# A change to a kernel

A Trainium2 kernel in Tile for eight cores. Each change is traced through the code before it is run; then its result is given, and at the end why.

## The inputs

From the reference program:

~~~python
D_MODEL = 1024
BATCH = 1
SEQ = 1024
DEPTH = 1
N_META = 16
GRID_W = 64
HEAD_DIM = 64
BLOCK = 128
A_HEADS = 4
B_HEADS = 8
NA_ROWS_MAX = 8
NA_COLS = 16
C_HEADS = 8
C_KV_HEADS = 2
WINDOW = 128
T5_BUCKETS = 32
T5_MAX_DIST = 128
D_FF = 2816
N_BRANCH = 3
BRANCH_W = 512
A_COLS = 3 * A_HEADS * 2 * HEAD_DIM
B_COLS = 3 * B_HEADS * HEAD_DIM
C_COLS = (C_HEADS + 2 * C_KV_HEADS) * HEAD_DIM
IN_COLS = A_COLS + B_COLS + C_COLS
EPS = 1e-6
NEG = -1e30
kernel_name = "hybrid_gated_diff_natten_swa_encoder"
_drawn_inputs = setup_float32
def setup_float32(seed: int = 0) -> dict:
    key = jax.random.key(0)
    ks = jax.random.split(key, 24)
    f32 = jnp.float32
    D = D_MODEL
    def nrm(k, shape, scale):
        return jax.random.normal(k, shape, f32) * scale
    def gain(k, shape):
        return 1.0 + 0.05 * jax.random.normal(k, shape, f32)
    return {
        "x": nrm(ks[0], (BATCH, SEQ, D), 1.0),
        "meta_tokens": nrm(ks[1], (N_META, D), 1.0),
        "t5_table": nrm(ks[2], (T5_BUCKETS, A_HEADS + C_HEADS), 0.5),
        "norm_ffn1": gain(ks[3], (DEPTH, D)),
        "w_ffn1_in": nrm(ks[4], (DEPTH, D, 2 * D_FF), D ** -0.5),
        "w_ffn1_out": nrm(ks[5], (DEPTH, D_FF, D), D_FF ** -0.5),
        "norm_mix": gain(ks[6], (DEPTH, D)),
        "w_in": nrm(ks[7], (DEPTH, D, IN_COLS), D ** -0.5),
        "lambda_q1": nrm(ks[8], (DEPTH, HEAD_DIM), 0.1),
        "lambda_k1": nrm(ks[9], (DEPTH, HEAD_DIM), 0.1),
        "lambda_q2": nrm(ks[10], (DEPTH, HEAD_DIM), 0.1),
        "lambda_k2": nrm(ks[11], (DEPTH, HEAD_DIM), 0.1),
        "subln_gain": gain(ks[12], (DEPTH, 2 * HEAD_DIM)),
        "natten_rpb": nrm(ks[13], (DEPTH, B_HEADS, 2 * NA_ROWS_MAX - 1, 2 * NA_COLS - 1), 0.5),
        "sink_logits": nrm(ks[14], (DEPTH, C_HEADS), 0.5),
        "w_branch": nrm(ks[15], (DEPTH, N_BRANCH, BRANCH_W, D), BRANCH_W ** -0.5),
        "w_gate": nrm(ks[16], (DEPTH, N_BRANCH, D, D), D ** -0.5),
        "w_out": nrm(ks[17], (DEPTH, D, D), D ** -0.5),
        "norm_ffn2": gain(ks[18], (DEPTH, D)),
        "w_ffn2_in": nrm(ks[19], (DEPTH, D, 2 * D_FF), D ** -0.5),
        "w_ffn2_out": nrm(ks[20], (DEPTH, D_FF, D), D_FF ** -0.5),
        "final_norm": gain(ks[21], (D,)),
    }
def setup_float32(seed=0):
    import zlib
    import numpy as np
    out = dict(_drawn_inputs(seed))
    spreads = {}
    factors = {'lambda_k1': 8.0,
     'lambda_q2': 8.0,
     'subln_gain': 3.041,
     'sink_logits': 72.43,
     'norm_ffn2': 3.164}
    for name, (base, spread) in spreads.items():
        noise = np.random.default_rng([zlib.crc32(name.encode()), seed]).standard_normal(out[name].shape)
        drawn = base * np.exp(spread * noise) if base else spread * noise
        out[name] = __import__('jax').numpy.asarray(drawn.astype(out[name].dtype))
    for name, factor in factors.items():
        out[name] = (out[name] * factor).astype(out[name].dtype)
    return out
def setup_inputs():
    return {k: jnp.asarray(v).astype(jnp.bfloat16) for k, v in setup_float32(0).items()}
~~~

## The kernel

This version passes the check below. Parts that the changes do not touch are left out, as marked.

~~~python
import math
import numpy as np
import ml_dtypes
import concourse.bass as bass
import concourse.libnrt as L
from concourse import mybir
from concourse.libnrt import PhysicalAddress
from concourse.alu_op_type import AluOpType as ALU
ACT = mybir.ActivationFunctionType
BF = mybir.dt.bfloat16
F32 = mybir.dt.float32
GR = [list(range(8))]
EPS = 1e-6
# ... lines 14 to 16 left out
def input_shard_spec():
    ab = ("core_a", "core_b")
    return {
        "x": (None, ab, None),
        "meta_tokens": (ab, None),
# ... lines 22 to 79 left out
HALVES = ((0, 132), (132, 128))
WCH = (256, 384, 384, 384)
def kernel(tc, ins, outs):
# ... lines 83 to 86 left out
    V, A, PE, G, S = nc.vector, nc.scalar, nc.tensor, nc.gpsimd, nc.sync
# ... lines 88 to 100 left out
    def sync_dep(d, on, why):
        tc.add_manual_dep(d.ins, on.ins.name, mybir.DependencyInfo(mybir.DependencyClass.Sync, mybir.DependencyReason.DATA), reason=why)
    def load(out, in_, depth=3, after=None):
        d = S.dma_start(out=out, in_=in_)
        if after is not None:
            sync_dep(d, after, "behind an exchange")
        if len(last_loads) >= depth:
            tc.add_manual_dep(d.ins, last_loads[-depth].ins.name,
                              mybir.DependencyInfo(mybir.DependencyClass.Sync, mybir.DependencyReason.DATA),
                              reason="bounded load queue")
        last_loads.append(d)
        return d
    with ExitStack() as es:
        es.enter_context(tc.manual_schedule())
        pool = es.enter_context(tc.sbuf_pool(name="sb", bufs=1))
        rot = es.enter_context(tc.sbuf_pool(name="rot", bufs=2))
        psA = es.enter_context(tc.psum_pool(name="psA", bufs=1))
        SPB = 3
        NB = dict(mm=1, s=3, pt=2, o=1, am=1)
        cyc = ["mm", "s", "pt", "am", "s", "o", "s", "pt"]
        ctr = [0]
        def mm(name="mm", tag=None, shape=(128, 512), dt=F32):
            if tag is None:
                tag = cyc[ctr[0] % 8]
                ctr[0] += 1
            return psA.tile(list(shape), dt, name=name, tag=tag, bufs=NB[tag])
        def mmb(name, tag=None):
            return mm(name, tag, (128, 8, 128), BF)
        xt = [pool.tile([128, 1024], BF, name=f"xt{t}", tag=f"xt{t}") for t in range(2)]
        xm = rot.tile([4, 1024], BF, name="xm", tag="sqx")
        idr = pool.tile([128, 256], BF, name="idr")
        ident = idr[:, 0:128]
        rev = idr[:, 128:256]
        nrow = pool.tile([24, 128], BF, name="nrow")
        zb = pool.tile([128, 512], BF, name="zb", tag="bB0")
        G.memset(zb[:], 0.0)
        zs = pool.tile([128, 1], F32, name="zs")
        A.activation(zs[:], zb[:, 0:1], ACT.Square)
        S.dma_start(out=xt[0][:], in_=ins["x"][0, 0:128, :])
        S.dma_start(out=xt[1][:], in_=ins["x"][0, 128:256, :])
        S.dma_start(out=idr[:], in_=c_id[:, :])
        S.dma_start(out=xm[:], in_=ins["meta_tokens"][:, :])
        for i, n in enumerate(("norm_ffn1", "norm_mix", "norm_ffn2")):
            A.dma_start(out=nrow[8 * i:8 * i + 8, :], in_=ins[n][0, :].rearrange("(k d) -> k d", d=128))
        wsrc = [zb[:, 0:128], zb[:]]
        def warm(n, w=512, tag="o"):
            if not n:
                return
            pw = mm("pw", tag)
            for _ in range(n):
                PE.matmul(pw[:, 0:w], lhsT=wsrc[0], rhs=wsrc[1][:, 0:w], start=True, stop=True)
        warm(11)
        wch = [pool.tile([128, 8, 2, w], BF, name=f"wi1_{i}", tag=f"wc{i}") for i, w in enumerate(WCH)]
        def load_wi(tiles, w, mid=None, only=(0, 1, 2, 3)):
            c0 = 0
            for i, n in enumerate(WCH):
                for h in range(2 if i in only else 0):
                    load(tiles[i][:, :, h, :],
                         w[0, :, bass.ds(p * 1408 + (2816 * h + c0), n)].rearrange("(kt k) c -> k kt c", k=128))
                c0 += n
                if mid is not None and i == 0:
                    mid()
        onehot = rot.tile([32, 2208], BF, name="onehot", tag="spA", bufs=SPB)
        t5 = pool.tile([32, 6], BF, name="t5")
        identf = pool.tile([128, 128], F32, name="identf")
        lamt = rot.tile([128, 4, 64], BF, name="lamt", tag="PA", bufs=4)
        subg = rot.tile([128, 128], BF, name="subg", tag="PA", bufs=4)
        sinkb = pool.tile([128, 4], BF, name="sinkb")
        vecB = rot.tile([4, 2208], BF, name="vecB", tag="spA", bufs=SPB)
        G.memset(vecB[:], 0.0)
        def mid():
            S.dma_start(out=onehot[:], in_=c_oh[:, :])
            S.dma_start(out=t5[:, 0:2], in_=ins["t5_table"][:, bass.ds(2 * p, 2)])
            S.dma_start(out=t5[:, 2:6], in_=ins["t5_table"][:, bass.ds(4 + 4 * p, 4)])
            S.dma_start(out=vecB[0:4, 689:689 + 960].rearrange("o (r c) -> o r c", c=64)[:, :, 0:31], in_=ins["natten_rpb"][0, :, :, :])
        load_wi(wch, ins["w_ffn1_in"], mid)
        ones = pool.tile([128, 1], BF, name="ones")
        V.memset(ones[:], 1.0)
        onesf = pool.tile([128, 128], F32, name="onesf")
        V.memset(onesf[:], 1.0)
        mh2 = pool.tile([128, 2], F32, name="mh")
        mh = mh2[:, 0:1]
        V.memset(mh2[:], -0.5)
        r1 = [pool.tile([128, 8, w], BF, name=f"r1_{i}") for i, (_, w) in enumerate(HALVES)]
        r4 = [r[:].rearrange("p k w -> p (k w)")[:, 0:1024].rearrange("p (k w) -> p k w", w=128) for r in r1]
        kva = pool.tile([128, 8, 512], BF, name="kva")
        kvb = pool.tile([128, 6, 512], BF, name="kvb")
        kvc = pool.tile([128, 4, 192], BF, name="kvc")
        met = pool.tile([128, 4, 40], BF, name="met")
        yP = [pool.tile([128, 6, 128], BF, name=f"yP{t}") for t in range(2)]
        kvb_f = kvb[:].rearrange("p s c -> p (s c)")
        r5 = [kvb_f[:, t * 1024:(t + 1) * 1024] for t in range(2)]
        gd = nc.dram_tensor("gd", [128, 4, 1024], BF)
        gat = [gd[:, :, :], kva[:].rearrange("p s c -> p (s c)").rearrange("p (g c) -> p g c", g=4)]
        G.memset(kvb[:, 0, :], 0.0)
        G.memset(kvb[:, 5, :], 0.0)
        rdy = pool.tile([128, 16], BF, name="rdy")
        kdm = pool.tile([128, 4, 8], BF, name="kdm")
        shared = [t[:] for t in (*r1, kva, kvb, kvc, met, *yP, rdy, kdm)] + [gd[:, :, :]]
        cc = es.enter_context(tc.collective(replica_groups=GR, shared_outs=shared, sems=24))
        sem = list(cc.sems)
        def send(plan):
            for arm in tc.SwitchCoreId([POOL], n=128):
                me = arm.logical % 8
                for dst, src, r, sm, mask in plan(me):
                    a = _peer(arm, r)
                    cc.remote_dma(dst, src, remote_sem=sm, pid=a.pnc, routing_id=a.rid, dma_engine_mask=mask)
        def rstd_col(ss, n, scale, tag):
            t = rot.tile([128, 2], F32, name=f"rc_{tag}", tag="rc", bufs=4)
            V.tensor_scalar(t[0:n, 0:1], ss, scale, EPS, op0=ALU.mult, op1=ALU.add)
            G.tensor_tensor(t[0:n, 1:2], t[0:n, 0:1], mh[0:n, :], op=ALU.pow)
            return t[0:n, 1:2]
        hT = pool.tile([128, 8, 260], F32, name="hT")
        gains = pool.tile([128, 24], F32, name="gains")
        pg = mm("pg", None, (128, 1024), BF)
        PE.transpose(pg[:, 0:24], nrow[:], ident[0:24, 0:24])
        xT = pool.tile([128, 8, 260], BF, name="xT", tag="xT")
        xn = pool.tile([128, 8, 260], BF, name="xn1", tag="xn")
        toks = [(xt[0], 128, 0), (xt[1], 128, 132), (xm, 4, 128)]
        xsq = pool.tile([128, 6], F32, name="xsq")
        xrs = pool.tile([128, 6], F32, name="xrs")
        for i, (xx, n, c0) in enumerate(toks):
            sq = rot.tile([128, 1024], BF, name=f"sq{i}", tag="sqx")
            if i == 1:
                V.tensor_tensor_reduce(sq[0:n, :], xx[:], xx[:], 1.0, 0.0, ALU.mult, ALU.add, xsq[0:n, i:i + 1])
            else:
                A.activation(sq[0:n, :], xx[:], ACT.Square, accum_out=xsq[0:n, i:i + 1])
        for n, a, b in ((128, 0, 2), (4, 2, 3)):
            V.tensor_scalar(xsq[0:n, 3 + a:3 + b], xsq[0:n, a:b], 1.0 / 1024, EPS, op0=ALU.mult, op1=ALU.add)
            G.tensor_tensor(xrs[0:n, a:b], xsq[0:n, 3 + a:3 + b], mh2[0:n, 0:b - a], op=ALU.pow)
        rss = [xrs[0:n, i:i + 1] for i, (xx, n, c0) in enumerate(toks)]
        V.tensor_copy(gains[:], pg[:, 0:24])
        pns = []
        for i, (xx, n, c0) in enumerate(toks):
            xs = rot.tile([128, 1024], BF, name=f"xs{i}", tag="PA", bufs=4)
            V.tensor_scalar(xs[0:n, :], xx[:], rss[i], None, op0=ALU.mult)
            pn = mmb(f"pn{i}", ["s", "s", "mm"][i])
            for k in range(8):
                PE.transpose(pn[:, k, 0:n], xs[0:n, k * 128:(k + 1) * 128], ident[0:n, 0:n])
            pns.append(pn)
        for k0, k1 in ((0, 3), (3, 6)):
            for i, (xx, n, c0) in enumerate(toks):
                kk = k1 if i < 2 else k1 + k0 // 3 * 2
                V.tensor_tensor(xn[:, k0:kk, c0:c0 + n], pns[i][:, k0:kk, 0:n],
                                gains[:, k0:kk].unsqueeze(2).broadcast_to([128, kk - k0, n]), op=ALU.mult)
        for k in (6, 7):
            for i, (xx, n, c0) in enumerate(toks[:2]):
                A.activation(xn[:, k, c0:c0 + n], pns[i][:, k, 0:n], ACT.Copy, scale=gains[:, k:k + 1])
        V.tensor_copy(identf[:], ident)
        def raw_T():
            for i, (xx, n, c0) in enumerate(toks):
                pr = mmb(f"pr{i}")
                for k in range(8):
                    PE.transpose(pr[:, k, 0:n], xx[:, k * 128:(k + 1) * 128], ident[0:n, 0:n])
                A.copy(xT[:, :, c0:c0 + n], pr[:, :, 0:n])
        vec5 = rot.tile([6, 2208], BF, name="vec5", tag="spA", bufs=SPB)
        def t5_mm():
            for c in range(0, 2208, 512):
                n = min(512, 2208 - c)
                pt = mm("pt5")
                PE.matmul(pt[0:6, 0:n], lhsT=t5[:], rhs=onehot[:, c:c + n], start=True, stop=True)
                A.copy(vec5[:, c:c + n], pt[0:6, 0:n])
        mK = [rot.tile([128, 1024], BF, name=f"mK{t}", tag="PA", bufs=4) for t in range(2)]
        for t in range(2):
            load(mK[t][:], c_mk[bass.ds(2 * g + t, 1), :, :].rearrange("t q c -> (t q) c"))
        for i, n in enumerate(("lambda_q1", "lambda_k1", "lambda_q2", "lambda_k2")):
            G.dma_start(out=lamt[:, i, :], in_=ins[n][0, :].partition_broadcast(128))
        G.dma_start(out=subg[:], in_=ins["subln_gain"][0, :].partition_broadcast(128))
        G.dma_start(out=sinkb[:], in_=ins["sink_logits"][0, :].partition_broadcast(128))
        wo1 = pool.tile([128, 11, 1024], BF, name="wo1", tag="wo")
        for j0, j1 in ((0, 3), (3, 6), (6, 9), (9, 11)):
            load(wo1[:, j0:j1, :], ins["w_ffn1_out"][0, j0 * 128:j1 * 128, :].rearrange("(j k) c -> k j c", k=128))
        def ffn_in(wt, xv, n, hid, tag, hooks={}, tags=None):
            jt = 0
            nt = [0]
            def bank(name):
                nt[0] += 1
                return mm(name, tags[nt[0] - 1] if tags and nt[0] <= len(tags) else None)
            first = [(bank(f"pg_{tag}"), bank(f"pu_{tag}")) for _ in range(2 if n == 128 else 0)]
            for k in range(8 if first else 0):
                for j in range(2):
                    for h in range(2):
                        PE.matmul(first[j][h][:, 0:n], lhsT=wt[0][:, k, h, j * 128:(j + 1) * 128], rhs=xv(k),
                                  start=(k == 0), stop=(k == 7))
            for ci, w in enumerate(WCH):
                for j in range(w // 128):
                    if first:
                        pgt, put = first.pop(0)
                    else:
                        pgt = bank(f"pg_{tag}")
                        put = bank(f"pu_{tag}")
                        for h, pt in ((0, pgt), (1, put)):
                            for k in range(8):
                                PE.matmul(pt[:, 0:n], lhsT=wt[ci][:, k, h, j * 128:(j + 1) * 128], rhs=xv(k),
                                          start=(k == 0), stop=(k == 7))
                    th = rot.tile([128, 260], F32, name=f"th_{tag}", tag="th")
                    A.activation(th[:, 0:n], pgt[:, 0:n], ACT.Tanh, scale=0.5)
                    gg = rot.tile([128, 260], F32, name=f"gg_{tag}", tag="gg")
                    V.scalar_tensor_tensor(gg[:, 0:n], in0=th[:, 0:n], scalar=1.0, in1=pgt[:, 0:n], op0=ALU.add, op1=ALU.mult)
                    V.tensor_tensor(hid[:, jt, 0:n], gg[:, 0:n], put[:, 0:n], op=ALU.mult)
# ... lines 301 to 304 left out
        ffn_in(wch, lambda k: xn[:, k, :], 260, hid, "f1", {1: raw_T, 3: t5_mm})
        S.dma_start(out=scrA[:, 0:1295], in_=vec5[0:2, bass.ds(881 - 256 * g, 1295)])
        S.dma_start(out=scrM[:, :], in_=vec5[2:6, bass.ds(881 - 256 * g, 272)])
        S.dma_start(out=scrC[:, :], in_=vec5[2:6, 896:1408])
        g0 = (3 - g) // 3
        g3 = g // 3
        S.dma_start(out=scrB[:, :], in_=vecB[:, bass.ds(769 + g0 * 128 - g3 * 128, 768)])
        def win(off, n):
            return ins["w_in"][0, :, bass.ds(off, n)].rearrange("(kt k) c -> k kt c", k=128)
# ... lines 314 to 323 left out
        def wq_loads(after):
            for i, o in enumerate((0, 1536, 3072)):
# ... lines 326 to 335 left out
        def bias_b(t):
            V.tensor_tensor(bB[t][:, :, 16:656], bB[1][:, :, 16:656], mK[t][:, 0:640].unsqueeze(1).broadcast_to([128, 4, 640]), op=ALU.add)
            V.memset(bB[t][:, :, 0:16], 0.0)
        def bias_c(t):
            V.tensor_tensor(bC[t][:, :, 16:400], bC[1][:, :, 16:400], mK[t][:, 640:1024].unsqueeze(1).broadcast_to([128, 4, 384]), op=ALU.add)
# ... lines 341 to 344 left out
        sdv = [pool.tile([128, 8, w], BF, name=f"sdv{hf}", tag=f"sdv{hf}") for hf, (c0, w) in enumerate(HALVES)]
        def ffn1_out(hf, d2):
            c0, w = HALVES[hf]
            po = mm("po")
            pv = po[:, 0:2 * w].rearrange("p (a b) -> p a b", b=w)
            for a in range(2):
                dt = d2 * 2 + a
                for j in range(11):
                    PE.matmul(pv[:, a, :], lhsT=wo1[:, j, dt * 128:(dt + 1) * 128], rhs=hid[:, j, c0:c0 + w],
                              start=(j == 0), stop=(j == 10))
            A.mul(sdv[hf][:, d2 * 2:d2 * 2 + 2, :], pv, 0.25)
            V.scalar_tensor_tensor(hT[:, d2 * 2:d2 * 2 + 2, c0:c0 + w], in0=pv, scalar=0.25,
                                   in1=xT[:, d2 * 2:d2 * 2 + 2, c0:c0 + w], op0=ALU.mult, op1=ALU.add)
# ... lines 358 to 360 left out
        def recv_add(c0, w, rbuf, sems, pc, sq, hg=None, gi=None):
            sl = slice(pc * 4, pc * 4 + 4)
            cc.wait_inc(sems[pc], 16, acquire=[rbuf[:, sl, :]])
            d = V.tensor_tensor(hT[:, sl, c0:c0 + w], hT[:, sl, c0:c0 + w], rbuf[:, sl, :], op=ALU.add)
            A.activation(sq[:, sl, 0:w], hT[:, sl, c0:c0 + w], ACT.Square)
            if hg is not None:
                gained(hg, c0, w, pc, gi)
            return d
        def gained(hg, c0, w, pc, gi):
            sl = slice(pc * 4, pc * 4 + 4)
            V.tensor_tensor(hg[:, sl, 0:w], hT[:, sl, c0:c0 + w],
                            gains[:, gi * 8 + pc * 4:gi * 8 + pc * 4 + 4].unsqueeze(2).broadcast_to([128, 4, w]), op=ALU.mult)
        def hg_tile(tag):
            return rot.tile([128, 8, 132], F32, name=f"hg_{tag}", tag="spA", bufs=SPB)
        def sq_tile(tag):
            return rot.tile([128, 8, 132], BF, name=f"sqT_{tag}", tag="sqx")
        def rms_sum(sq, w, tag):
            ps = mm(f"rs_{tag}")
            for col, o in enumerate((0, 4) if w > 128 else (0,)):
                for k in range(8):
                    PE.matmul(ps[:, col:col + 1], lhsT=sq[:, k, o:o + 128], rhs=ones[:], start=(k == 0), stop=(k == 7))
            return ps
        def rms_r(ps, w, tag):
            nc_ = 2 if w > 128 else 1
            rc = rot.tile([128, 4], F32, name=f"rc_{tag}", tag="rc", bufs=4)
            V.tensor_scalar(rc[:, 0:nc_], ps[:, 0:nc_], 1.0 / 1024, EPS, op0=ALU.mult, op1=ALU.add)
            G.tensor_tensor(rc[:, 2:2 + nc_], rc[:, 0:nc_], mh2[:, 0:nc_], op=ALU.pow)
            return rc
        def rms_d(rc, w, tag):
            dg = rot.tile([128, 132], F32, name=f"dg_{tag}", tag="dg", bufs=2)
            V.tensor_scalar(dg[:, 0:128], identf[:], rc[:, 2:3], None, op0=ALU.mult)
            if w > 128:
                V.tensor_scalar(dg[:, 128:132], identf[:, 124:128], rc[:, 3:4], None, op0=ALU.mult)
# ... lines 394 to 396 left out
        def rms_b(dg, hg, w, out, tag):
            pb = mm(f"rb_{tag}")
            PE.matmul(pb[:, 0:w], lhsT=onesf[:], rhs=dg[:, 0:w], start=True, stop=True)
            for k0, k1 in ((0, 1), (1, 3), (3, 8)):
                V.tensor_tensor(out[:, k0:k1, 0:w], hg[:, k0:k1, 0:w], pb[:, 0:w].unsqueeze(1).broadcast_to([128, k1 - k0, w]), op=ALU.mult)
# ... lines 402 to 415 left out
        xnT = [pool.tile([128, 8, w], BF, name=f"xnT{i}", tag=f"xnT{i}") for i, (_, w) in enumerate(HALVES)]
# ... lines 417 to 421 left out
        def wg_loads():
            for b in range(3):
                for q in range(2):
                    load(wg[:, b, q * 4:q * 4 + 4, :], ins["w_gate"][0, b, q * 512:(q + 1) * 512, :].rearrange("(kt k) c -> k kt c", k=128), 2)
        wq_loads(e1a)
        wg_loads()
        QT = pool.tile([128, 6, 2, 128], BF, name="QT", tag="xn")
# ... lines 429 to 432 left out
        for gg_ in range(4):
            for s, T in enumerate(_slot_tiles(gg_)):
                if T is not None:
                    dests.setdefault(T, []).append((gg_, s))
        s_kva = [sem[19], sem[20]]
        def kv_send(t, part):
            for arm in tc.SwitchCoreId([POOL], n=128):
# ... lines 440 to 447 left out
                def piece(src, ds):
                    for lst, nr in ((near, True), (far, False)):
                        d = [x for x, n_ in ds if n_ == nr]
                        if d:
                            lst.append(([src], d))
                if part == "a":
                    piece(kvS[t][:, 0:512], [dst(h2, kva[:, T, :]) for h2 in range(4)])
                else:
                    piece(kvS[t][:, 512:1024], [dst(h, kvb[:, sl, :]) for h, sl in dests[T]])
# ... lines 457 to 469 left out
        def k_evac(t, w, i, pk):
            dst = kvc[:, 1 + t, 0:128] if i == 4 else kvS[t][:, i * 128 + 256 * (i // 2):(i + 1) * 128 + 256 * (i // 2)]
            (A.copy if i % 2 else V.tensor_copy)(dst, pk[:, 0:128])
            if w > 128:
                V.tensor_copy(metS[:, i, :], pk[:, 128:132])
        def qkv_k(t, X, w, tiles=(0, 1, 2, 3, 4)):
            pks = {i: mm("pk") for i in tiles}
# ... lines 477 to 481 left out
        def qkv_vbc(t, X, w):
            pv1 = mm("pv1")
# ... lines 484 to 487 left out
        def qkv_va(t, X, w):
            pv2 = mm("pv2")
            for k in range(8):
                PE.matmul(pv2[:, 0:256], lhsT=X[:, k, 0:128], rhs=wv[:, k, 128:384], start=(k == 0), stop=(k == 7))
            A.copy(kvS[t][:, 256:512], pv2[:, 0:256])
        def qkv_vm(X):
            pvm = mm("pvm")
# ... lines 495 to 501 left out
        def qkv_q(t, X, i):
            pq = mm("pq")
            for k in range(8):
                PE.matmul(pq[:, 0:128], lhsT=wq[:, k, i * 128:(i + 1) * 128], rhs=X[:, k, 0:128], start=(k == 0), stop=(k == 7))
            if i % 2:
                A.mul(QT[:, i, t, ::-1], pq[:, 0:128], 0.125)
            else:
                V.tensor_scalar(QT[:, i, t, ::-1], pq[:, 0:128], 0.125, None, op0=ALU.mult)
# ... lines 510 to 514 left out
        def lambdas():
            for i in range(2):
                V.tensor_tensor_reduce(ltmp[:], lamt[:, 2 * i, :], lamt[:, 2 * i + 1, :], 1.0, 0.0, ALU.mult, ALU.add, lsm[:, i:i + 1])
            A.activation(lsm[:, 2:4], lsm[:, 0:2], ACT.Exp)
            V.tensor_tensor(lsm[:, 4:5], lsm[:, 3:4], lsm[:, 2:3], op=ALU.subtract)
            V.tensor_scalar(lsm[:, 5:6], lsm[:, 4:5], -0.2, None, op0=ALU.add)
            V.tensor_scalar(nsink[:], sinkb[:], -1.0, None, op0=ALU.mult)
            V.tensor_scalar(subg8[:], subg[:], 0.8, None, op0=ALU.mult)
# ... lines 523 to 529 left out
        X0, X1 = xnT
# ... lines 531 to 542 left out
        rms_b(rm1, hg1, 128, X1, "m1")
# ... lines 544 to 546 left out
        qkv_k(1, X1, 128, (2, 3, 4))
        qkv_vbc(1, X1, 128)
        kv_send(1, "bc")
        bias_c(0)
        qkv_k(1, X1, 128, (0, 1))
        qkv_va(1, X1, 128)
        kv_send(1, "a")
        lambdas()
        cc.wait_inc(s_kv[0], 32, acquire=[kvb[:], kvc[:, 0, :], kvc[:, 3, :], met[:], kdm[:]])
        meta_kv()
        qkv_q(1, X1, 0)
        qkv_q(1, X1, 1)
        bias_b(1)
        bias_c(1)
        for i in range(2, 6):
            qkv_q(1, X1, i)
        pvt = mm("pvt", "pt", (128, 1024), BF)
        for i in range(5):
            n = 128 if i < 4 else 64
            PE.transpose(pvt[0:16, i * 128:i * 128 + n], metc[0:n, 5 + i, :], ident[0:n, 0:n])
# ... lines 567 to 569 left out
        wsrc[:] = [ident, xnT[0][:].rearrange("p k w -> p (k w)")[:, 0:512]]
        gth = pool.tile([128, 4, 2, 3, 128], BF, name="gth")
        gps = {}
        def gate(t, dt, b, tag="mm"):
            if b == 0:
                gps[0] = mm("pgate", tag)
# ... lines 576 to 579 left out
            def f():
                if b == 2:
                    A.activation(gth[:, dt, t, :, :].rearrange("p b q -> p (b q)"), pgt[:, 0:384], ACT.Tanh, scale=0.5)
            return f
        gates = [(t, dt, b) for t in range(2) for dt in range(4) for b in range(3)]
        for i in range(6):
            gate(*gates.pop(0), ["mm", "o"][i // 3])()
        kvw = cc.wait_inc(s_kv[1], 32, acquire=[kvb[:], kvc[:, 0, :], kvc[:, 3, :], met[:], kdm[:]])
# ... lines 588 to 590 left out
        for b in range(3):
            load(wbr[:, b, 0:2, :], ins["w_branch"][0, b, bass.ds(p * 256, 256), :].rearrange("(kt k) c -> k kt c", k=128))
            load(wbr[:, b, 2:4, :], ins["w_branch"][0, b, bass.ds(256 - p * 256, 256), :].rearrange("(kt k) c -> k kt c", k=128))
        wout = pool.tile([128, 4, 1024], BF, name="wout")
        for q in range(2):
            load(wout[:, q * 2:q * 2 + 2, :], ins["w_out"][0, q * 256:(q + 1) * 256, :].rearrange("(kt k) c -> k kt c", k=128))
        wch2 = [pool.tile([128, 8, 2, w], BF, name=f"wi2_{i}", tag=f"wc{i}") for i, w in enumerate(WCH)]
        load_wi(wch2, ins["w_ffn2_in"], None, (0, 1, 2))
        wo2 = pool.tile([128, 11, 1024], BF, name="wo2", tag="wo")
        for j0, j1 in ((0, 3), (3, 6), (6, 9), (9, 11)):
            load(wo2[:, j0:j1, :], ins["w_ffn2_out"][0, j0 * 128:j1 * 128, :].rearrange("(j k) c -> k j c", k=128))
        load_wi(wch2, ins["w_ffn2_in"], None, (3,))
        yTt = pool.tile([128, 2, 6, 128], BF, name="yTt", tag="xT")
# ... lines 604 to 610 left out
        def sp_tile(j, m, w):
            if m and j % 2:
                return pool.tile([128, w], F32, name=f"sp{j}", tag="hid")
            return rot.tile([128, w], F32, name="spA", tag="spA", bufs=SPB)
        def y_of(t):
            if "y" not in st[t]:
                st[t]["y"] = rot.tile([128, 768], BF, name=f"y{t}", tag="y", bufs=1)
            return st[t]["y"]
        def a_sx(t, h, j):
            d = st[t]
            if h == 0:
                d["smA"] = rot.tile([128, 16], F32, name="smA", tag="smA")
                d["rA"] = rot.tile([128, 8], F32, name="rA", tag="rA")
                d["am"] = mm("am", "am")
            nm = rot.tile([128, 8], F32, name="nmA", tag="nmA", bufs=3)
# ... lines 626 to 628 left out
            d["sp", "A", h] = sp
            sm = {}
            def S_(c, m):
                sm[c, m] = mm("sA", "s")
                PE.matmul(sm[c, m][:], lhsT=qs[m], rhs=kva[64 * m:64 * m + 64, c * 4:c * 4 + 4, h * 128:(h + 1) * 128], start=True, stop=True)
            def X_(c, m):
                V.tensor_tensor_reduce(sp[m][:, 16 + c * 512:16 + (c + 1) * 512], sm[c, m][:], bA[t][:, h, 16 + c * 512:16 + (c + 1) * 512],
                                       -1.0, nm[:, 4 * m + c:4 * m + c + 1], ALU.add, ALU.min, nm[:, 4 * m + c + 1:4 * m + c + 2])
# ... lines 637 to 641 left out
            for m in range(2):
                V.tensor_tensor_reduce(sp[m][:, 0:16], mt[:, 16 * m:16 * m + 16], bA[t][:, h, 0:16], -1.0,
                                       1e30, ALU.add, ALU.min, nm[:, 4 * m:4 * m + 1])
# ... lines 645 to 648 left out
        def a_e(t, h, j):
            d = st[t]
            sp, nm = d["sp", "A", h], d["nm", h]
            d["P", "A", h] = []
            for m in range(2):
                P = rot.tile([128, 1040], BF, name="PA", tag="PA", bufs=4)
                A.activation(P[:], sp[m][:], ACT.Exp, scale=-1.0, bias=nm[:, 4 * m + 2:4 * m + 3], accum_out=d["smA"][:, 8 * h + m:8 * h + m + 1])
                d["P", "A", h].append(P)
        def a_d(t, h, j):
# ... lines 658 to 660 left out
            dg = [rot.tile([128, 128], BF, name=f"dgA{m}", tag=f"dgA{m}") for m in range(2)]
            V.tensor_scalar(dg[0][:], ident, sums[:, 2:3], None, op0=ALU.mult)
            V.tensor_scalar(dg[1][:], ident, sums[:, 3:4], neglam, op0=ALU.mult, op1=ALU.mult)
            d["dg", h] = dg
        def a_t(t, h, j):
            d = st[t]
            Ps, dg = d["P", "A", h], d["dg", h]
            d["pp", h] = []
            for c in range(2):
                pp = mm("pta", "pt")
                d["pp", h].append(pp)
# ... lines 672 to 678 left out
        def a_v(t, h, j):
            d = st[t]
            PT = rot.tile([128, 9, 128], BF, name="PTA", tag="PTA")
            for c in range(2):
                A.copy(PT[:, 4 * c:4 * c + 4, :], d["pp", h][c][:].rearrange("p (a b) -> p a b", b=128))
            A.copy(PT[:, 8, :], d["am"][:, 64:192])
            d["PT", "A", h] = PT
        def a_o(t, h, j):
# ... lines 687 to 689 left out
            PT = d["PT", "A", h]
            for b in range(8):
                PE.matmul(po, lhsT=PT[:, b, :], rhs=kva[:, b, 256 + h * 128:256 + (h + 1) * 128], start=(b == 0), stop=False)
            PE.matmul(po, lhsT=PT[:, 8, :], rhs=vm[:, h * 128:(h + 1) * 128], start=False, stop=True)
            if h == 1:
                oc = rot.tile([128, 2, 128], F32, name="oc", tag="th")
                rA = d["rA"]
                def f1():
                    (A.copy if t else V.tensor_copy)(oc[:].rearrange("p a b -> p (a b)"), oA)
                    for hh in range(2):
                        os_ = rot.tile([128, 128], F32, name="osq", tag="osq", bufs=1)
                        A.activation(os_[:], oc[:, hh, :], ACT.Square, accum_out=rA[:, hh:hh + 1])
                def f2():
                    V.tensor_scalar(rA[:, 2:4], rA[:, 0:2], 1.0 / 128, EPS, op0=ALU.mult, op1=ALU.add)
                    G.tensor_tensor(rA[:, 4:6], rA[:, 2:4], mh2[:], op=ALU.pow)
                def f3():
                    y = y_of(t)
                    for hh in range(2):
                        V.scalar_tensor_tensor(y[:, hh * 128:(hh + 1) * 128], in0=oc[:, hh, :], scalar=rA[:, 4 + hh:5 + hh], in1=subg8[:], op0=ALU.mult, op1=ALU.mult)
                pre0[j + 4].append(f1)
                pre[j + 5].append(f2)
                pre[j + 6].append(f3)
        def b_sx(t, h, j):
            d = st[t]
            if h == 0:
                d["sB"] = rot.tile([128, 16], F32, name="sB", tag="sB")
            sB = d["sB"]
            ko = (h // 2) * 128
            sp = [sp_tile(j, m, 656) for m in range(2)]
            d["sp", "B", h] = sp
            q = [QT[64 * m:64 * m + 64, 2 + h // 2, t, :] for m in range(2)]
            p1 = [mm("sB1", "s") for m in range(2)]
            for m in range(2):
                PE.matmul(p1[m][:, 0:16], lhsT=q[m], rhs=metc[64 * m:64 * m + 64, 2 + h // 2, :], start=True, stop=True)
            for m in range(2):
                PE.matmul(p1[m][:, 16:400], lhsT=q[m], rhs=kvb[64 * m:64 * m + 64, t:t + 3, ko:ko + 128], start=True, stop=True)
            def X1(m):
                c = 2 * (h + m)
                V.tensor_tensor_reduce(sp[m][:, 0:400], p1[m][:, 0:400], bB[t][:, h + m, 0:400], -1.0, 1e30, ALU.add, ALU.min, sB[:, c:c + 1])
            p2 = mm("sB2", "s")
            def S2(m):
                PE.matmul(p2[:, 256 * m:256 * m + 256], lhsT=q[m], rhs=kvb[64 * m:64 * m + 64, t + 3:t + 5, ko:ko + 128], start=True, stop=True)
            def X2(m):
                c = 2 * (h + m)
                V.tensor_tensor_reduce(sp[m][:, 400:656], p2[:, 256 * m:256 * m + 256], bB[t][:, h + m, 400:656], -1.0, sB[:, c:c + 1], ALU.add, ALU.min, sB[:, c + 1:c + 2])
            S2(0)
            X1(0)
            X2(0)
            X1(1)
            return lambda: (S2(1), X2(1))
        def b_e(t, h, j):
            d = st[t]
            sB = d["sB"]
            d["P", "B", h] = []
            for m in range(2):
                hh = h + m
                P = rot.tile([128, 656], BF, name="PB", tag="PA", bufs=4)
                A.activation(P[:], d["sp", "B", h][m][:], ACT.Exp, scale=-1.0, bias=sB[:, 2 * hh + 1:2 * hh + 2], accum_out=sB[:, 8 + hh:9 + hh])
                d["P", "B", h].append(P)
        def b_t(t, h, j):
            d = st[t]
            d["ps", "B", h] = []
            for P in d["P", "B", h]:
                ps = mmb("ptp", "pt")
                for i in range(5):
                    PE.transpose(ps[:, i, :], P[:, 16 + i * 128:16 + (i + 1) * 128], ident)
                PE.transpose(ps[:, 5, :], P[:, 0:128], ident)
                d["ps", "B", h].append(ps)
        def b_v(t, h, j):
            d = st[t]
            d["PT", "B", h] = []
            for m, ps in enumerate(d["ps", "B", h]):
                PT = rot.tile([128, 6, 128], BF, name="PT", tag="PT", bufs=3)
                eng = V.tensor_copy if m and not (t and h) else A.copy
                eng(PT[:], ps[:, 0:6, :])
                d["PT", "B", h].append(PT)
        def b_o(t, h, j):
            d = st[t]
            sB = d["sB"]
            if h == 0:
                d["oB"] = mm("oB", "o")
            poB = d["oB"]
            for m in range(2):
                PT = d["PT", "B", h][m]
                hh = h + m
                for b in range(5):
                    PE.matmul(poB[:, hh * 64:(hh + 1) * 64], lhsT=PT[:, b, :], rhs=kvb[:, t + b, 256 + hh * 64:256 + (hh + 1) * 64], start=(b == 0), stop=False)
                PE.matmul(poB[:, hh * 64:(hh + 1) * 64], lhsT=PT[:, 5, :], rhs=vm[:, 256 + hh * 64:256 + (hh + 1) * 64], start=False, stop=True)
            if h == 2:
                def f():
                    V.reciprocal(sB[:, 12:16], sB[:, 8:12])
                    V.tensor_tensor(y_of(t)[:, 256:512].rearrange("p (h e) -> p h e", e=64), poB[:, 0:256].rearrange("p (h e) -> p h e", e=64),
                                    sB[:, 12:16].unsqueeze(2).broadcast_to([128, 4, 64]), op=ALU.mult)
                pre[j + 4].append(f)
        def c_sx(t, h, j):
            d = st[t]
            if h == 0:
                d["sC"] = rot.tile([128, 24], F32, name="sC", tag="sC")
# ... lines 788 to 791 left out
            p1 = [mm("sC1", "s") for m in range(2)]
# ... lines 793 to 796 left out
            for m in range(2):
                hh = h + m
                V.tensor_tensor_reduce(sp[m][:], p1[m][:, 0:400], bC[t][:, hh, :], -1.0, nsink[:, hh:hh + 1], ALU.add, ALU.min, sC[:, hh:hh + 1])
            if h == 2:
                def f1():
                    V.tensor_tensor(sC[:, 8:12], sC[:, 0:4], nsink[:], op=ALU.subtract)
                    A.activation(sC[:, 12:16], sC[:, 8:12], ACT.Exp)
                def f2():
                    V.tensor_tensor(sC[:, 16:20], sC[:, 12:16], sC[:, 4:8], op=ALU.add)
                    V.reciprocal(sC[:, 20:24], sC[:, 16:20])
                def f3():
                    V.tensor_tensor(y_of(t)[:, 512:768].rearrange("p (h e) -> p h e", e=64), d["oC"][:, 0:256].rearrange("p (h e) -> p h e", e=64),
                                    sC[:, 20:24].unsqueeze(2).broadcast_to([128, 4, 64]), op=ALU.mult)
                def f4():
                    d["pyt"] = mmb("pyt", "mm")
                    for i in range(6):
                        PE.transpose(d["pyt"][:, i, :], y_of(t)[:, i * 128:(i + 1) * 128], rev)
                def f5():
                    (A.copy if t else V.tensor_copy)(yT[t], d["pyt"][:, 0:6, :])
                    send(lambda me, t=t: [(yP[t][:], yT[t], me ^ 1, s_e3[t], 0xFFFF)])
                pre[j + 2].append(f1)
                pre[j + 3].append(f2)
                pre0[j + 4].append(f3)
                jl = max(i for i, u in enumerate(units) if u[1] == t)
                post[jl + 4].append(f4)
                pre0[jl + 5].append(f5)
        def c_e(t, h, j):
# ... lines 824 to 826 left out
            for m in range(2):
                hh = h + m
                P = rot.tile([128, 400], BF, name="PC", tag="PA", bufs=4)
                A.activation(P[:], d["sp", "C", h][m][:], ACT.Exp, scale=-1.0, bias=sC[:, hh:hh + 1], accum_out=sC[:, 4 + hh:5 + hh])
                d["P", "C", h].append(P)
        def c_t(t, h, j):
            d = st[t]
            ps = mmb("ptp", "pt")
            for m, P in enumerate(d["P", "C", h]):
                for i in range(3):
                    PE.transpose(ps[:, 3 * m + i, :], P[:, 16 + i * 128:16 + (i + 1) * 128], ident)
                PE.transpose(ps[:, 6 + m, :], P[:, 0:128], ident)
            d["ps", "C", h] = ps
        def c_v(t, h, j):
            d = st[t]
            ps = d["ps", "C", h]
            PT = rot.tile([128, 9, 128], BF, name="PTC", tag="PTA")
            (A.copy if t else V.tensor_copy)(PT[:, 0:8, :], ps[:])
            d["PT", "C", h] = PT
        def c_o(t, h, j):
            d = st[t]
            if h == 0:
                d["oC"] = mm("oC", "o")
# ... lines 850 to 857 left out
        stages = {
            "A": (a_sx, a_e, a_d, a_t, a_v, a_o),
# ... lines 860 to 862 left out
        units = [(u[0], t, int(u[1])) for t, o in enumerate(("B0 B2 A0 A1 C0 C2", "B0 A0 A1 B2 C0 C2")) for u in o.split()]
# ... lines 864 to 871 left out
        def branch(t, dt, tag="mm"):
            pz = mm("pz", tag)
# ... lines 874 to 879 left out
        def branch_v(t, dt, pz):
            zz = rot.tile([128, 384], F32, name="zz", tag="sqx")
            V.scalar_tensor_tensor(zz[:], in0=gth[:, dt, t, :, :].rearrange("p b q -> p (b q)"), scalar=1.0, in1=pz[:, 0:384],
                                   op0=ALU.add, op1=ALU.mult)
            V.tensor_tensor(zz[:, 0:128], zz[:, 0:128], zz[:, 128:256], op=ALU.add)
            V.tensor_tensor(mg[t][:, dt, :], zz[:, 0:128], zz[:, 256:384], op=ALU.add)
        def w_out(t, d4, tag):
            c0 = HALVES[t][0]
            po = mm("pwo", tag)
# ... lines 889 to 894 left out
        def w_out_v(t, d4, po):
            c0 = HALVES[t][0]
            pv = po[:].rearrange("p (a b) -> p a b", b=128)
            sl = slice(d4 * 4, d4 * 4 + 4)
            A.mul(s4[t][:, sl, :], pv, 0.5)
            V.scalar_tensor_tensor(hT[:, sl, c0:c0 + 128], in0=pv, scalar=0.5, in1=hT[:, sl, c0:c0 + 128], op0=ALU.mult, op1=ALU.add)
# ... lines 901 to 904 left out
        def later(k, f):
            post[k].append(lambda: mid_[k + 1].append(f()))
        def spin(k, w, src=0):
            def f():
                for o in range(0, w, 256):
                    ww = min(256, w - o)
                    PE.matmul(st[src]["am"][:, 192:192 + ww], lhsT=ident, rhs=xnT[0][:, 0:2, 0:128][:, 0:2, 0:ww // 2], start=True, stop=True)
            post[k].append(f)
        def now(k, f):
            post[k].append(lambda: f()())
        def soon(k, f):
            post[k].append(lambda: mid0[k + 1].append(f()))
        gtag = ["mm"] * 8
        plan_g = (0, 0, 0, 1, 1, 1, 2, 2, 2, 3, 3, 3, 6, 6, 6, 7, 7, 7)
        for i, k in enumerate(plan_g):
            soon(k, lambda a=gates.pop(0), tg=gtag[i // 3]: gate(*a, tg))
        assert not gates
        for dt, k in enumerate((10, 11, 11, 11)):
            later(k, lambda dt=dt, k=k: (e3_wait(0) if dt == 0 else None, branch(0, dt, "mm" if dt < 2 else "s"))[1])
        later(12, lambda: w_out(0, 0, "s"))
        later(12, lambda: w_out(0, 1, "s"))
        def e4_recv(t, tag):
            sq = sq_tile(tag)
            for pc in range(2):
                recv_add(HALVES[t][0], 128, r4[t], s_e4[t], pc, sq)
            return sq
# ... lines 931 to 933 left out
        for k in range(n + 3):
# ... lines 935 to 942 left out
            warm(WARM_T.get(k, 0), tag="mm")
# ... lines 944 to 948 left out
            if k == n + 2:
                sqf0.append(e4_recv(0, "f0"))
# ... lines 951 to 955 left out
            warm(WARM_O.get(k, 0), tag="mm")
# ... lines 957 to 959 left out
        h2bt = pool.tile([128, 2, 8, 128], BF, name="h2bt", tag="xT")
        hid2t = pool.tile([128, 2, 11, 128], BF, name="hid2t", tag="hid")
        s5t = pool.tile([128, 2, 1024], BF, name="s5t", tag="xn")
        fing = rot.tile([128, 1024], BF, name="fing", tag="PA", bufs=4)
        S.dma_start(out=fing[:], in_=ins["final_norm"][:].partition_broadcast(128))
# ... lines 965 to 971 left out
        def h2_copy(t):
            A.mul(h2bt[:, t, :, :], hT[:, :, HALVES[t][0]:HALVES[t][0] + 128], 2.0)
        pfs = {}
        PCS = [[(0, 512), (512, 512)], [(0, 512), (512, 256), (768, 256)]]
        PTG = [["s", "s"], ["pt", "s", "s"]]
        def cols(t, c):
            c0, n = PCS[t][c]
            return slice(c0, c0 + n), c0, n
        def ffn2_out(t, c):
            cs, c0, n = cols(t, c)
            po = mm("pf", PTG[t][c])
# ... lines 983 to 985 left out
            for a in range(n // 128):
                PE.matmul(po[:, a * 128:(a + 1) * 128], lhsT=h2bt[:, t, c0 // 128 + a, :], rhs=ident, start=False, stop=(a == n // 128 - 1))
            A.mul(s5t[:, t, cs], po[:, 0:n], 0.25)
        def e5_send(t, c):
            cs, c0, n = cols(t, c)
# ... lines 991 to 995 left out
        gb = [rot.tile([128, 512], F32, name=f"gb{t}", tag="spA", bufs=SPB) for t in range(2)]
        def final_c(t, c):
            cs, c0, n = cols(t, c)
            sq = rot.tile([128, 512], BF, name=f"sqo{t}{c}", tag="sqx")
            cc.wait_inc(s_e5[t][c], 16, acquire=[r5[t][:, cs]])
            V.scalar_tensor_tensor(base[t][:, cs], in0=pfs[t, c][:, 0:n], scalar=0.25, in1=r5[t][:, cs], op0=ALU.mult, op1=ALU.add)
            A.activation(sq[:, 0:n], base[t][:, cs], ACT.Square, scale=1.0 / 32, accum_out=fst[t][:, c:c + 1])
            if t == 0:
                G.tensor_tensor(base[t][:, cs], base[t][:, cs], fing[:, cs], op=ALU.mult)
            elif c == 0:
                V.tensor_tensor(gb[t][:], base[t][:, cs], fing[:, cs], op=ALU.mult)
        def final(t):
            fs = fst[t]
            if len(PCS[t]) == 3:
                V.tensor_tensor(fs[:, 0:1], fs[:, 0:1], fs[:, 1:2], op=ALU.add)
            m = len(PCS[t])
            V.tensor_scalar(fs[:, 4:5], fs[:, 0:1], fs[:, m - 1:m], EPS, op0=ALU.add, op1=ALU.add)
            G.tensor_tensor(fs[:, 3:4], fs[:, 4:5], mh, op=ALU.pow)
# ... lines 1014 to 1034 left out
        warm(6, tag="am")
# ... lines 1036 to 1041 left out
        warm(1, tag="am")
# ... lines 1043 to 1049 left out
        for arm in tc.SwitchCoreId([POOL], n=128):
            me = arm.logical % 8
            if me == 0:
                lists = ([], [])
                for r in range(8):
                    a = _peer(arm, r)
                    lists[r // 4].append(([yT[1][:, 0, 0:16]], [bass.Dst(rdy[:], rid=a.rid, pnc=a.pnc, write_sem=sem[18].sem)]))
# ... lines 1057 to 1094 left out
~~~

## The check

Each version is built for the chip and then run in the instruction-level simulator with its race detector on. The run must end, and the outputs must be finite and agree with the reference within bounds. A version can fail by a data race, a semaphore race, a deadlock, NaN or inf, wrong values, a read of memory that it has not written, or a refusal by the build. The simulator fills memory that was never written with NaN and refuses most reads of bytes that still belong to an earlier tile. Tile gives a tile its slot at its first write; tiles of one tag take their slots in the order in which the code first writes them, while other ready work may be reordered; a deadlock over slots is found when the kernel is built.

## Change 1, to the kernel above

~~~diff
--- before.py
+++ after.py
@@ -721,22 +721,17 @@
             p1 = [mm("sB1", "s") for m in range(2)]
             for m in range(2):
                 PE.matmul(p1[m][:, 0:16], lhsT=q[m], rhs=metc[64 * m:64 * m + 64, 2 + h // 2, :], start=True, stop=True)
+            p2 = mm("sB2", "s")
             for m in range(2):
                 PE.matmul(p1[m][:, 16:400], lhsT=q[m], rhs=kvb[64 * m:64 * m + 64, t:t + 3, ko:ko + 128], start=True, stop=True)
-            def X1(m):
+            for m in range(2):
+                PE.matmul(p2[:, 256 * m:256 * m + 256], lhsT=q[m], rhs=kvb[64 * m:64 * m + 64, t + 3:t + 5, ko:ko + 128], start=True, stop=True)
+            for m in range(2):
                 c = 2 * (h + m)
                 V.tensor_tensor_reduce(sp[m][:, 0:400], p1[m][:, 0:400], bB[t][:, h + m, 0:400], -1.0, 1e30, ALU.add, ALU.min, sB[:, c:c + 1])
-            p2 = mm("sB2", "s")
-            def S2(m):
-                PE.matmul(p2[:, 256 * m:256 * m + 256], lhsT=q[m], rhs=kvb[64 * m:64 * m + 64, t + 3:t + 5, ko:ko + 128], start=True, stop=True)
-            def X2(m):
+            for m in range(2):
                 c = 2 * (h + m)
                 V.tensor_tensor_reduce(sp[m][:, 400:656], p2[:, 256 * m:256 * m + 256], bB[t][:, h + m, 400:656], -1.0, sB[:, c:c + 1], ALU.add, ALU.min, sB[:, c + 1:c + 2])
-            S2(0)
-            X1(0)
-            X2(0)
-            X1(1)
-            return lambda: (S2(1), X2(1))
         def b_e(t, h, j):
             d = st[t]
             sB = d["sB"]
~~~

### Trace

1. The diff is one hunk in `b_sx`.
 - `p2 = mm("sB2", "s")` moves above the second `p1` loop; same tag `s`, 3 buffers.
 - The closure `S2(m)` becomes a loop: two back-to-back matmuls into columns 0:256 and 256:512 of `p2`.
 - `X1(m)` becomes a loop: two reductions of `p1[m][:, 0:400]` into `sp[m]` and `sB`.
 - `X2(m)` becomes a loop: two reductions of `p2` halves into `sp[m][:, 400:656]`.
 - The ordered calls, and the returned `lambda: (S2(1), X2(1))`, are gone; `b_sx` now returns None.

2. Return value. Could None break the caller? The caller lies in left-out lines. `c_sx` is another score stage; its printed end is `pre0[jl + 5].append(f5)`, with no return at the end. A None from a score stage is therefore already met there, unless a left-out line returns early. Nothing printed makes None a failure.

3. Slots of tag `s`. Does moving the `mm` call change the slot order? A tile takes its slot at its first write. First writes are `p1[0]` (16 columns), `p1[1]` (16 columns), then `p2` at m=0: before and after alike. Three tiles fill three slots. For the next unit, say B2 after B0, each slot is freed by that tile's last reader: `p1[0]` by X1(0), `p1[1]` by X1(1), `p2` by X2(1). All of those are now issued inside `b_sx`, ahead of the next unit's score matmuls. No slot cycle appears.

4. Values of the reductions. For h=0, c is 0 then 2; for h=2, c is 4 then 6. X1 writes `sB[:, c:c+1]`, X2 reads that as its seed and writes `sB[:, c+1:c+2]`. Both X1 run before both X2, so each seed exists. `sp[m]` is filled over 0:400 and 400:656, and `b_e` reads all 656 columns. Each reduction has one PSUM input, with `bB` in SBUF, which is legal for VectorE. Widths also match: t:t+3 gives 3 x 128 = 384 = 400-16, and t+3:t+5 gives 256.

5. Accumulation bits. Does `start=True` of the second `p2` matmul harm the first half? It clears the bank's bits, not its data, and each half is a single matmul with `stop=True`. No later add goes to columns 0:256, so the values would stand if the writes were ordered.

6. The two `p2` matmuls on the array. For m=0, `q[0]` is `QT[0:64, ...]` and the moving operand is `kvb[0:64, ...]`: contraction rows 0 to 63. For m=1 both start at partition 64: rows 64 to 127. These are two different row tiles of one tiling mode. Both outputs cover 128 partitions of the same tile: 512 fp32, exactly 2048 bytes, one bank. The column halves differ, but a bank conflict goes by bank and quadrant, not by address. The Trainium skill's PSUM page says that different row tiles may not access one bank at the same time, that software must order them, and that such a pair raises the collision error at 4 or more columns per matmul; here each has 256.

7. Does anything order them? The pair is adjacent on TensorE and no other engine touches `p2` between them. Tile gives two TensorE instructions on one bank queue order only, which does not suffice across row tiles. The Trainium skill's TensorE page says matmuls on distinct row groups run concurrently, with starts about 4 ns apart, though starts and ends follow program order. So 256 columns of each overlap.

8. What ordered them before? The old sequence was S2(0), X1(0), X2(0), X1(1), and later S2(1). X2(0) on VectorE read `p2` after S2(0); S2(1), writing the same bank, had to wait for that read under the bank-level dependency. Thus S2(0) had completed before S2(1) began. The change places X2(0) after both matmuls, so that chain is lost.

9. The `p1` matmuls also alternate row tiles, 0, 64, 0, 64, but m=0 writes bank `p1[0]` and m=1 writes `p1[1]`. Two live tiles never share a bank, so that pair is safe. The new pair runs in all four B units, B0 and B2 for both t, beginning at the first.

10. Weighing: values, slots and seeds close. The unordered row-tile writes into the single `p2` bank do not; they are met at the first B unit, before any output exists. The forecast is a PSUM bank conflict reported as a race. The remaining doubt is whether the checker models two TensorE writes this way.

Verdict before the run: it fails with a data race (chance of passing: 14 in 100).

### Result

The version failed with a data race.

~~~text
concourse.bass_interp.WorkerRaceCondition: Worker process crashed during simulation: 2 (exit code 1), 3 (exit code 1), 7 (exit code 1)
Worker 2 raised bass_rust.PsumBankConflict: PSUM bank conflict (core 1): PE WRITE(sB2_2343) and the earlier PE WRITE(sB2_2343) both use PSUM bank 2, partitions 0-31, and nothing orders them: the earlier instruction is PE instruction #1496 and engine PE is only synchronized with PE instructions through #1380. PSUM collision: two Tensor Engine matmuls from different row tiles (stationary operands at SBUF partitions 0 and 64, tiling mode 64x128) write the same PSUM bank quadrant (partitions 0-127 and 0-127) without ordering. The PE array runs different row tiles of one tiling mode concurrently; o [cut]
Prior Instruction I-2346 :  PE Matmult wait:S[DVE_88]>=107 out=[dt.float32@sB2_2343_set:[[512, 128], [1, 256]]] in=[dt.bfloat16@kvb_173_set+1536:[[3072, 64], [512, 2], [1, 128]], dt.bfloat16@QT_1357_set+512:[[1536, 64], [1, 128]]] start_tensor_calc=True stop_tensor_calc=True tile_size=(64, 128) tile_position=(0, 0) ldweights=False  layer=timed_kernel
Current Instruction I-2347 :  PE Matmult out=[dt.float32@sB2_2343_set+256:[[512, 128], [1, 256]]] in=[dt.bfloat16@kvb_173_set+198144:[[3072, 64], [512, 2], [1, 128]], dt.bfloat16@QT_1357_set+98816:[[1536, 64], [1, 128]]] start_tensor_calc=True stop_tensor_calc=True tile_size=(64, 128) tile_position=(64, 0) ldweights=False  update:S[PE_88]+=2 layer=timed_kernel
Prior Instruction Traceback:
File "kernel.py", line 937, in kernel
rest = run(0, k)
File "kernel.py", line 862, in run
return stages[br][stage](t, h, j)
File "kernel.py", line 728, in b_sx
PE.matmul(p2[:, 256 * m:256 * m + 256], lhsT=q[m], rhs=kvb[64 * m:64 * m + 64, t + 3:t + 5, ko:ko + 128], start=True, stop=True)
~~~

## Trying a fix

Steps 6 to 8 found this fault: I-2346 (prior, tile_position (0, 0)) and I-2347 (current, (64, 0)) are the m=0 and m=1 writes of `p2`, sB2_2343, in bank 2. The repair must put the bank-level wait on X2(0) back between them; all eight PSUM banks are tagged already.

~~~diff
--- before.py
+++ after.py
@@ -727,9 +727,6 @@
             for m in range(2):
                 PE.matmul(p2[:, 256 * m:256 * m + 256], lhsT=q[m], rhs=kvb[64 * m:64 * m + 64, t + 3:t + 5, ko:ko + 128], start=True, stop=True)
-            for m in range(2):
                 c = 2 * (h + m)
                 V.tensor_tensor_reduce(sp[m][:, 0:400], p1[m][:, 0:400], bB[t][:, h + m, 0:400], -1.0, 1e30, ALU.add, ALU.min, sB[:, c:c + 1])
-            for m in range(2):
-                c = 2 * (h + m)
                 V.tensor_tensor_reduce(sp[m][:, 400:656], p2[:, 256 * m:256 * m + 256], bB[t][:, h + m, 400:656], -1.0, sB[:, c:c + 1], ALU.add, ALU.min, sB[:, c + 1:c + 2])
         def b_e(t, h, j):
~~~

The one loop issues S2(0), X1(0), X2(0), S2(1), X1(1), X2(1). X2(0) waits for the first write of `p2`, and the second write waits for X2(0), so the two row tiles are ordered. Tag `s` still has three tiles per unit, and both seeds precede their readers. The build already accepted the None return. A second fault hidden behind the first crash is the remaining, small risk. Chance of passing: 93 in 100.

The patched version passed the check.

The run confirms that one loop with `S2(1)` behind `X2(0)` passes; it was not run on a chip. The patch cures the fault. It gives up the back-to-back pair in `p2`, but keeps all score work inside `b_sx`, without a returned lambda. "The repair must put the bank-level wait on X2(0) back": not the sole remedy, since a fourth tag `s` tile first written behind `X1(0)` would separate the banks, untested.

## Why change 1 failed

The rule that decides the case is on the Trainium skill's PSUM page: different row tiles may not write one bank at the same time, and software must order them. Before the change, VectorE's read of `p2` in `X2(0)` waited for `S2(0)`, and `S2(1)`, a write to the same bank, waited for that read.

A chip could be affected too: the PSUM page measured that two TensorE writes from different row tiles of one tiling mode into one bank and quadrant raise error 1004 at 4 or more fp32 columns per matmul; here each has 256. This pair on a chip: not run.

The trace in hindsight. The forecast of the trace was right. Steps 6, 7 and 8 decided it and hold. Recounted: 2 x 256 fp32 = 2048 bytes, 16 + 384 = 400, 2 x 128 = 256. Step 10's doubt whether the checker models two TensorE writes is settled by the message: it does. Step 2 leaned on left-out lines for the caller; the crash came during simulation, after the build had run the kernel code, and the patched version, which also returns None, passed. So the None return is harmless, and no second fault was hidden behind the first.

To carry over. When matmuls on different row tiles (here operands at partitions 0 and 64) are grouped together, check whether they write one PSUM bank in the same quadrant, and whether anything beyond queue order, such as another engine's read between them, still orders the second write behind the first.
